# A change to a kernel

A Trainium2 kernel in raw Bass. Each change is traced through the code before it is run; then its result is given, and at the end why.

## The inputs

From the reference program:

~~~python
D_MODEL = 1024
BATCH = 1
SEQ = 128
DEPTH = 1
DEC_BATCH = 1
DEC_SEQ = 512
PAST_LEN = 256
GRID_W = 64
D_MIX = D_MODEL
D_LRU = D_MIX // 2
LRU_BLOCKS = 8
LRU_BW = D_LRU // LRU_BLOCKS
LRU_C = 8.0
CONV_W = 4
CONV_LEFT = 2
D_HGRN = D_MIX - D_LRU
HG_HEADS = 4
HG_DK = D_HGRN // HG_HEADS
HG_DV = D_HGRN // HG_HEADS
CHUNK = 16
N_EXPERTS = 16
EC_CAPACITY_FACTOR = 2
D_EXPERT = D_MODEL
N_MOD = 6
IN_SIZES = (D_LRU, D_LRU, D_HGRN, D_HGRN, D_HGRN, D_HGRN, D_HGRN)
D_IN = sum(IN_SIZES)
EPS = 1e-6
kernel_name = "hybrid_rglru_hgrn2_ec_moe_diffusion_step"
_drawn_inputs = setup_inputs
def setup_inputs(seed: int = 0) -> dict:
    key = jax.random.key(seed)
    ks = jax.random.split(key, 32)
    f32 = jnp.float32
    nrm = lambda k, shape, s: jax.random.normal(k, shape, f32) * s
    u = jax.random.uniform(ks[14], (DEPTH, 2, D_LRU), f32, minval=0.9, maxval=0.999)
    a0 = u ** (1.0 / LRU_C)
    return {
        "x_prompt": nrm(ks[0], (BATCH, SEQ, D_MODEL), 1.0),
        "x_sample": nrm(ks[1], (DEC_BATCH, DEC_SEQ, D_MODEL), 1.0),
        "state_lru": nrm(ks[2], (DEC_BATCH, DEPTH, 2, D_LRU), 0.5),
        "state_hgrn": nrm(ks[3], (DEC_BATCH, DEPTH, 2, HG_HEADS, HG_DK, HG_DV), 0.5),
        "c": nrm(ks[4], (DEC_BATCH, D_MODEL), 1.0),
        "c_ctx": nrm(ks[5], (D_MODEL,), 1.0),
        "w_ada": nrm(ks[6], (DEPTH, D_MODEL, N_MOD * D_MODEL), 0.5 * D_MODEL ** -0.5),
        "b_ada": nrm(ks[7], (DEPTH, N_MOD * D_MODEL), 0.01),
        "norm_mix": 1.0 + nrm(ks[8], (DEPTH, D_MODEL), 0.02),
        "w_in": nrm(ks[9], (DEPTH, D_MODEL, D_IN), D_MODEL ** -0.5),
        "conv_w": nrm(ks[10], (DEPTH, CONV_W, D_LRU), CONV_W ** -0.5),
        "conv_b": nrm(ks[11], (DEPTH, D_LRU), 0.01),
        "lru_wa": nrm(ks[12], (DEPTH, 2, LRU_BLOCKS, LRU_BW, LRU_BW), LRU_BW ** -0.5),
        "lru_ba": nrm(ks[13], (DEPTH, 2, D_LRU), 0.01),
        "lru_wx": nrm(ks[15], (DEPTH, 2, LRU_BLOCKS, LRU_BW, LRU_BW), LRU_BW ** -0.5),
        "lru_bx": nrm(ks[16], (DEPTH, 2, D_LRU), 0.01),
        "lru_lambda": jnp.log(a0) - jnp.log1p(-a0),
        "norm_lru": 1.0 + nrm(ks[17], (DEPTH, D_LRU), 0.02),
        "hgrn_gamma": nrm(ks[18], (2, DEPTH + 1, D_HGRN), 0.5),
        "norm_hgrn": 1.0 + nrm(ks[19], (DEPTH, HG_DV), 0.02),
        "w_out": nrm(ks[20], (DEPTH, D_MIX, D_MODEL), D_MIX ** -0.5),
        "norm_ffn": 1.0 + nrm(ks[21], (DEPTH, D_MODEL), 0.02),
        "w_router": nrm(ks[22], (DEPTH, D_MODEL, N_EXPERTS), D_MODEL ** -0.5),
        "w_gate": nrm(ks[23], (DEPTH, N_EXPERTS, D_MODEL, D_EXPERT), D_MODEL ** -0.5),
        "w_up": nrm(ks[24], (DEPTH, N_EXPERTS, D_MODEL, D_EXPERT), D_MODEL ** -0.5),
        "w_down": nrm(ks[25], (DEPTH, N_EXPERTS, D_EXPERT, D_MODEL), D_EXPERT ** -0.5),
        "norm_final": 1.0 + nrm(ks[26], (D_MODEL,), 0.02),
    }
def setup_inputs(seed=0):
    import zlib
    import numpy as np
    out = dict(_drawn_inputs(seed))
    spreads = {}
    factors = {'state_lru': 4.627,
     'state_hgrn': 8.0,
     'norm_mix': 3.513,
     'lru_ba': 8.0,
     'lru_bx': 8.0,
     'norm_lru': 8.0,
     'norm_hgrn': 8.0,
     'norm_ffn': 7.726,
     'norm_final': 2.785}
    for name, (base, spread) in spreads.items():
        noise = np.random.default_rng([zlib.crc32(name.encode()), seed]).standard_normal(out[name].shape)
        drawn = base * np.exp(spread * noise) if base else spread * noise
        out[name] = __import__('jax').numpy.asarray(drawn.astype(out[name].dtype))
    for name, factor in factors.items():
        out[name] = (out[name] * factor).astype(out[name].dtype)
    return out
~~~

## The kernel

This version passes the check below. Parts that the changes do not touch are left out, as marked.

~~~python
import numpy as np
import concourse.bass as bass
from concourse import mybir
from contextlib import ExitStack
F32 = mybir.dt.float32
I32 = mybir.dt.int32
U32 = mybir.dt.uint32
ALU = mybir.AluOpType
ACT = mybir.ActivationFunctionType
AX = mybir.AxisListType
P = 128
D = 1024
KT = D // P
TS, TP = 512, 128
T = TS + TP
NT = T // P
# ... lines 17 to 19 left out
LT = 4
# ... lines 21 to 26 left out
EPS = 1e-6
SLOTS = 6
# ... lines 29 to 35 left out
AT_ONCE = ("c", "c_ctx", "norm_mix", "norm_ffn")
# ... lines 37 to 39 left out
    ROW0[_name] = _at
    _at += _rows
# ... lines 42 to 48 stand in the diff
for _what, _slot in LOADS:
    SLOT_OF[_what] = (_slot, TURNS[_slot])
    TURNS[_slot] += 1
# ... lines 52 to 59 stand in the diff
FILL += [[(IN_GR, 0), (IN_GR, 1)], [(IN_GR, 2), (IN_GR, 3)]]
HEAD0 = [(IN_Q, 0), (IN_OG, 0), (IN_FF, 0), (IN_FB, 0), (IN_V, 0)]
EARLY = FILL[1].pop(0)
USE = {item: n for n, item in enumerate(HEAD0 + [EARLY] + [item for fill in FILL for item in fill])}
# ... lines 64 to 67 left out
def program(nc, x_prompt, x_sample, state_lru, state_hgrn, c, c_ctx, w_ada, b_ada, norm_mix, w_in,
# ... lines 69 to 75 left out
    with ctx:
# ... lines 77 to 79 left out
        def sem(name):
            return ctx.enter_context(nc.semaphore(name))
        ring = sb("ring", [P, SLOTS, KT, 512])
# ... lines 83 to 90 left out
        ident = sb("ident", [P, P])
# ... lines 92 to 94 left out
        bv = sb("bv", [P, N_MODT])
        mods = sb("mods", [P, N_MODT, 2])
        mix_scale = sb("mix_scale", [P, KT, 2])
# ... lines 98 to 107 left out
        ada_sb = sb("ada_sb", [P, 2 * P])
        eps = sb("eps", [P, 1])
# ... lines 110 to 119 left out
        stat = sb("stat", [P, 4, NT])
# ... lines 121 to 131 left out
        p45, p67 = ps("p45"), ps("p67")
        hT = reg_a[:, :].rearrange("p (k t) -> p k t", k=KT)
        acc = reg_a[:, :].rearrange("p (i d) -> p i d", i=NT)
        yT = reg_b[:, :].rearrange("p (k t) -> p k t", k=KT)
        x_tok = reg_c[:, 0:NT * D].rearrange("p (i d) -> p i d", i=NT)
# ... lines 137 to 180 left out
        which = reg_d[:, 2 * D:2 * D + T]
# ... lines 182 to 204 left out
        hid_s = reg_b[:, 1280:1280 + D]
        hid_p = reg_b[:, 2304:2304 + 512]
        hsT = reg_b[:, 2816:2816 + D].rearrange("p (k n) -> p k n", k=KT)
        hpT = reg_b[:, 3840:3840 + 512].rearrange("p (m q) -> p m q", m=4)
        xg_s = reg_c[:, 0:D]
        xg_p = reg_c[0:32, D:2 * D]
# ... lines 211 to 216 stand in the diff
            if n < 2:
# ... lines 218 to 229 stand in the diff
        loaded = [sem(f"ring_loaded{s}") for s in range(SLOTS)]
        freed = [sem(f"ring_freed{s}") for s in range(SLOTS)]
        pe_cols, pv_done = sem("param_columns"), sem("param_columns_copied")
        cs_done = sem("cond_silu")
        ada_zero, adr_ps, adr_done = sem("mod_sums_zeroed"), sem("mod_rows_in_psum"), sem("mod_rows_copied")
        ada_ps, ada_add, mods_done = sem("mods_turned"), sem("mods_added"), sem("mods_done")
        rows_ps, rows_cp, rows_st = sem("mod_rows_turned"), sem("mod_rows_ready"), sem("mod_rows_stored")
# ... lines 237 to 243 stand in the diff
        gate_ps, gate_in = sem("gate_sums"), sem("gates_sigmoid")
        gates_done, a_done = sem("lru_gates"), sem("lru_decay")
# ... lines 246 to 289 left out
        def cols(name, a=0, b=None):
            n = ROWS_OF[name] if b is None else b
            return pv[:, ROW0[name] + a:ROW0[name] + n]
# ... lines 293 to 304 stand in the diff
                return [(slice(0, T), ap[:, 0:T])]
            return [(slice(0, TS), ap[:, 0:TS][:, ::-1]), (slice(TS, T), ap[:, TS:T][:, ::-1])]
        block = ctx.enter_context(nc.Block())
        @block.sync
        def _(sp_eng):
# ... lines 310 to 316 stand in the diff
                    sp_eng.wait_ge(freed[s], turn)
                src = {"ada": w_ada_v, "in": w_in_v, "out": w_out_v}[kind][:, :, i * 512:(i + 1) * 512]
                sp_eng.dma_start(ring[:, s], src).then_inc(loaded[s], 16)
            with sp_eng.Fori(0, PAIRS) as i:
                for m, kh, e in PAIR_LOADS:
                    s, turn = chunk(m, kh, e)
                    sp_eng.wait_ge(freed[s], i * 2 + turn)
                    wsrc = {"g": w_gate, "u": w_up, "d": w_down}[m][0]
                    src = wsrc[bass.ds(i * 2 + e, 1), kh * 512:(kh + 1) * 512, :]
                    sp_eng.dma_start(wide[:, s], src.rearrange("o (p k) n -> p (o k) n", p=P)).then_inc(loaded[s], 16)
            for e in range(2):
                for kind in range(2):
                    sp_eng.wait_ge(added[e][kind], 16 * (PAIRS - 1))
            for i in range(NT):
                sp_eng.dma_start(acc[:, i, :], sum_rows[i * P:(i + 1) * P, :]).then_inc(back, 16)
            for i in range(NT):
                sp_eng.wait_ge(f_y, i + 1)
                dst = y_sample[0, i * P:(i + 1) * P, :] if i < NT - 1 else y_prompt[0]
                sp_eng.dma_start(dst, acc[:, i, :]).then_inc(y_dma, 16)
            sp_eng.wait_ge(y_dma, NT * 16)
        @block.gpsimd
        def _(pool):
            nc.gpsimd.memset(eps[:, :], EPS).then_inc(s_consts, 1)
            nc.gpsimd.memset(ident[:, :], 0.0).then_inc(pool_step, 1)
            nc.gpsimd.memset(ones[:, :], 1.0).then_inc(s_consts, 1)
            pool.wait_ge(pool_step, 1)
            nc.gpsimd.affine_select(out=ident[:, :], in_=ident[:, :], compare_op=ALU.not_equal, fill=1.0, base=0,
                                    pattern=[[-1, P]], channel_multiplier=1).then_inc(s_consts, 1)
            nc.gpsimd.memset(causal[:, :], 1).then_inc(pool_step, 1)
            pool.wait_ge(pool_step, 2)
            nc.gpsimd.affine_select(out=causal[:, :], in_=causal[:, :], compare_op=ALU.is_ge, fill=0.0, base=0,
                                    pattern=[[1, P]], channel_multiplier=-1).then_inc(s_consts, 1)
            nc.gpsimd.memset(reg_e[:, :], 0.0).then_inc(s_zero, 1)
            pool.wait_ge(s_zero, 1)
            for name, r in ROWS_OF.items():
# ... lines 352 to 358 stand in the diff
                        src = w[0, d].rearrange("(j h) p e -> h p j e", h=2)[hf]
                        at = 64 * (hf ^ g)
                        pool.dma_start(wbd[at:at + 64, g, d, :, 64 * hf:64 * hf + 64], src).then_inc(s_wbd, 16)
# ... lines 362 to 370 stand in the diff
                if u == 0:
                    pool.wait_ge(lru_y, 1)
# ... lines 373 to 393 left out
            def rows_out(i):
# ... lines 395 to 397 left out
                nc.gpsimd.tensor_tensor(in_fours(h_tok[i % 2]), fours(acc[:, i, :]),
                                        stat[:, 3, i:i + 1].unsqueeze(2).unsqueeze(3).to_broadcast([P, 2, 4, P]), ALU.mult).then_inc(pool_step, 1)
# ... lines 400 to 404 left out
            pool.wait_ge(gr_y, LT)
# ... lines 406 to 420 left out
            for half in range(2):
                pool.sem_inc(freed[SLOT_OF[("out", half)][0]], 1)
# ... lines 423 to 426 left out
            for i in range(PAIRS - 1):
# ... lines 428 to 432 left out
                pool.indirect_dma_start(sum_rows, bass.IndirectOffsetOnAxis(row_s[0:CS, i:i + 1], 0), out_s[0:CS, :], None,
                                        compute_op=ALU.add).then_inc(added[0][0], 16)
                pool.wait_ge(added[0][0], 16 * (i + 1))
                pool.indirect_dma_start(sum_rows, bass.IndirectOffsetOnAxis(row_b[:, i:i + 1], 0), out_s[CS:2 * CS, :], None,
                                        compute_op=ALU.add).then_inc(added[1][0], 16)
                pool.wait_ge(out_done, 3 * i + 6)
                pool.indirect_dma_start(sum_rows, bass.IndirectOffsetOnAxis(row_p[0:CP, i:i + 1], 0), out_p[0:CP, :], None,
                                        compute_op=ALU.add).then_inc(added[0][1], 16)
                pool.wait_ge(added[0][1], 16 * (i + 1))
                pool.indirect_dma_start(sum_rows, bass.IndirectOffsetOnAxis(row_b[0:CP, 8 + i:9 + i], 0), out_p[32:32 + CP, :], None,
                                        compute_op=ALU.add).then_inc(added[1][1], 16)
# ... lines 444 to 450 left out
        def _(pe):
            def mm(out, lhsT, rhs, start=True, stop=True, **kw):
# ... lines 453 to 459 stand in the diff
                    pe.wait_ge(gate_in, 3 + n)
                else:
                    pe.wait_ge(empty[n % 2], n // 2)
            def project_sample(item, ks=range(KT)):
# ... lines 464 to 471 left out
            def project_prompt(item):
# ... lines 473 to 476 left out
                for k in range(KT):
                    r = mm(pa[n % 2][:, TS:T], ring[:, s, k, j * P:(j + 1) * P], hT[:, k, TS:T], k == 0, k == KT - 1)
                r.then_inc(full, 1)
                if j == HEADS - 1:
                    pe.wait_ge(full, n + 1)
                    pe.sem_inc(freed[s], 1)
            def project(item):
# ... lines 484 to 494 stand in the diff
                    for q in range(4):
# ... lines 496 to 536 stand in the diff
                        pe.sem_inc(freed[s], 1)
            def gates(j, d):
                n = 4 * j + 2 * d
                pe.wait_ge(conv_done, (2, 4, 7, 8)[j])
                if n == 0:
                    pe.wait_ge(s_wbd, 16 * 9)
                    pe.wait_ge(xr_in, LT)
                elif n == 2:
                    pe.wait_ge(xr_in, LT)
# ... lines 546 to 554 left out
            def lru_sum():
                pe.wait_ge(lsq_done, LT + 1)
                pe.wait_ge(gate_in, 4 * LT)
                mm(p45[:, 0:TS], ones[:, :], sq[0][:, 0:TS])
                mm(p45[:, TS:T], ones[:, :], sq[0][:, TS:T]).then_inc(ln_ps, 1)
                nc.tensor.transpose(p67[0:8, 0:P], lru_last[:, :, :].rearrange("p d j -> p (d j)"), ident[:, :]).then_inc(lst_ps, 1)
            def head_norm(h):
# ... lines 562 to 564 left out
                mm(p45[:, TS:T], ones[:, :], hn[:, TS:T]).then_inc(hn_ps, 1)
# ... lines 566 to 632 left out
            def gate_prompt(a, b):
# ... lines 634 to 640 left out
                if b == LT * KT:
                    r.then_inc(full, 1)
                    pe.wait_ge(full, N_USE + 1)
                    pe.sem_inc(freed[s], 1)
            def y_last(half, ks):
                s = SLOT_OF[("out", half)][0]
                for k in ks:
                    if k == LT and half == 0:
                        pe.wait_ge(empty[0], N_USE // 2 + 1)
                    elif k == 0:
                        pe.wait_ge(gr_y, LT + 1)
# ... lines 652 to 654 left out
            def y_sums(i, a, b):
                m = N_USE + i
                for n in range(a, b):
# ... lines 658 to 666 left out
                    if i == 0 and k < LT:
                        pe.wait_ge(gr_y, k + 1)
                    r = mm(pa[m % 2][:, half * 512:half * 512 + 512], yT[:, k, i * P:(i + 1) * P], ring[:, s, k, :],
                           at == 0, at == KT - 1)
# ... lines 671 to 703 stand in the diff
            project_sample(HEAD0[0], range(0, 4))
# ... lines 705 to 720 left out
            for u in range(UNITS):
# ... lines 722 to 727 left out
                elif u in ADA_UNIT:
                    pe.wait_ge(sc_done, NSC * u)
                if u in ADA_UNIT:
                    ada_sum(ADA_UNIT[u])
# ... lines 732 to 738 stand in the diff
                    for k in range(KT):
                        r = mm(p45[0:NE, 768:770], w_rt[:, k, :], mods[:, 3 * KT + k, :], k == 0, k == KT - 1)
# ... lines 741 to 839 left out
            mm(slots_in_s[0:CS, 16:24], idf_h[1], ident[0:NE, 1:NE:2]).then_inc(slots_ps, 1)
# ... lines 841 to 858 left out
            def add_rows(i):
# ... lines 860 to 862 left out
                for half in range(2):
                    cols = slice(512 * half, 512 * half + 512)
                    pe.wait_ge(out_done, 3 * PAIRS + (1 + half if i < 3 else 3))
                    if i < NT - 1:
                        r = mm(dst[:, cols], which[:, i * P:(i + 1) * P], out_s[:, cols])
                    else:
                        rows = slice(64 * half, 64 * half + 64)
                        r = mm(dst[:, cols], which[rows, TS:T], out_q[rows, :])
                    r.then_inc(oh_ps, 1)
            def pair(i, head, last=False):
# ... lines 873 to 879 stand in the diff
                        k = 4 * kh + k4
                        for q in range(P // SW):
                            rows = slice(q * SW, (q + 1) * SW)
                            w = wide[:, chunk(m, kh, q * SW // CS)[0], k4, cols]
                            r = mm(dst[rows, cols], xT[:, k, rows], w, k == 0, k == KT - 1)
                            if (m, kh, half, k4) == ("u", 1, 1, 3) and q % 2 == 1:
                                r.then_inc(freed[chunk(m, kh, q // 2)[0]], 1)
                    return r
                def prompt_sums(m, kh, xT, dst):
                    for k4 in range(4):
                        k = 4 * kh + k4
                        for q in range(4):
# ... lines 892 to 895 left out
                            if k4 == 3 and half == 1 and (m, kh) != ("u", 1):
                                r.then_inc(freed[s], 1)
# ... lines 898 to 991 left out
        def _(act):
            steps = [0]
            def chain(ins):
                steps[0] += 1
                ins.then_inc(act_step, 1)
                act.wait_ge(act_step, steps[0])
            def A(out, in_, f, **kw):
                return nc.scalar.activation(out, in_, f, **kw)
            for name in AT_ONCE:
                r = ROWS_OF[name]
# ... lines 1002 to 1046 stand in the diff
                    act.wait_ge(pads_zero, 1)
                if j >= 2:
# ... lines 1049 to 1052 left out
                A(xpad[j % 2][:, ns + CONV_LEFT:ns + CONV_LEFT + TP], four[j][:, TS:T], ACT.Copy).then_inc(xr_in, 1)
            for j in range(LT):
                conv_input(j)
            def lru_gates(j):
# ... lines 1057 to 1059 left out
                for d in range(2):
                    for g in range(2):
                        n = 4 * j + 2 * d + g
                        act.wait_ge(gate_ps, n + 1)
                        A((rg, ig)[g][b][d], gate_at(j, d, g)[:, 0:T], ACT.Sigmoid,
                          bias=col(("lru_ba", "lru_bx")[g], 4 * d + j)).then_inc(gate_in, 1)
                if j == 0:
                    act.wait_ge(sp_done, 1)
                for d in range(2):
                    act.wait_ge(gate_in, 4 * j + 2 * d + 1)
                    A(th[b][d], rg[b][d], ACT.Tanh, scale=sp[:, 3, 4 * d + j:4 * d + j + 1]).then_inc(gates_done, 1)
            def lru_exp(j):
                b = j % 2
                act.wait_ge(gates_done, 2 * j + 2)
                for d in range(2):
                    A(rg[b][d], rg[b][d], ACT.Exp, scale=sp[:, 4, 4 * d + j:4 * d + j + 1]).then_inc(a_done, 1)
            def lru_root(j):
                for d in range(2):
                    act.wait_ge(z_done, 2 * j + d + 1)
                    A(th[j % 2][d], th[j % 2][d], ACT.Sqrt).then_inc(sqrt_done, 1)
# ... lines 1080 to 1083 left out
            def projected(item):
# ... lines 1085 to 1087 left out
                src, e = pa[n % 2][:, 0:T], empty[n % 2]
# ... lines 1089 to 1194 left out
            def rows_in(count):
                act.wait_ge(xs_ps, count + 1)
                for k in range(KT // 2, KT):
                    r = A(xsT[:, k, :], p67[:, k * P:(k + 1) * P], ACT.Identity, bias=x_mod[:, 1, 0, k:k + 1],
                          scale=x_mod[:, 0, 0, k:k + 1])
                r.then_inc(xs_done, 1)
            for i in range(NT):
# ... lines 1202 to 1225 left out
                if i == NT - 2:
                    act.wait_ge(full, N_USE + 1)
                    A(gate_p, pa[0][:, 0:LT * P], ACT.Gelu_apprx_tanh).then_inc(empty[0], 1)
            def hidden(i):
# ... lines 1230 to 1233 left out
                s, turn = chunk("g", 1, 1)
                act.wait_ge(freed[s], i * 2 + turn + 1)
                A(in_fours(hid_p), fours(p45[:, 0:512]), ACT.Silu).then_inc(silu_done, 1)
                turned = ((hsT[:, 0:4, :].rearrange("p k n -> p (k n)"), pa[0][:, 0:512]),
                          (hpT.rearrange("p m q -> p (m q)"), pa[0][:, 512:1024]),
                          (hsT[:, 4:8, :].rearrange("p k n -> p (k n)"), p45[:, 0:512]))
                for n, (dst, src) in enumerate(turned):
                    act.wait_ge(ht2_ps, i * 3 + n + 1)
                    A(dst, src, ACT.Copy).then_inc(ht2_done, 1)
# ... lines 1243 to 1247 left out
            for i in range(NT):
# ... lines 1249 to 1251 left out
                A(h_tok[i % 2], acc[:, i, :], ACT.Square, accum_out=stat[:, 0, i:i + 1]).then_inc(f_ss, 1)
                act.wait_ge(f_ss, i + 1)
                A(stat[:, 2, i:i + 1], stat[:, 0, i:i + 1], ACT.Sqrt, bias=eps[:, 0:1], scale=1.0 / D).then_inc(f_std, 1)
        @block.vector
        def _(dve):
            steps = [0]
            def chain(ins):
                steps[0] += 1
                ins.then_inc(dve_step, 1)
                dve.wait_ge(dve_step, steps[0])
            V = nc.vector
# ... lines 1263 to 1312 stand in the diff
            gam = cols("hgrn_gamma").rearrange("p (d l h) -> p d l h", d=2, l=2)
            V.tensor_tensor(dgam[:, :].rearrange("p (d h) -> p d h", d=2), gam[:, :, 0, :], gam[:, :, 1, :],
# ... lines 1315 to 1323 left out
            for n in range(15, 0, -2):
                chain(V.tensor_tensor(acc8, acc8, w2, ALU.mult))
                chain(V.tensor_scalar(acc8, acc8, 1.0 / n, None, ALU.add))
            chain(V.tensor_tensor(acc8, acc8, w, ALU.mult))
            chain(V.tensor_scalar(acc8, acc8, 2.0, None, ALU.mult))
            chain(V.tensor_scalar(sp[:, 5, :], sp[:, 5, :], 0.0, None, ALU.max))
# ... lines 1330 to 1344 stand in the diff
                src_s = xpad[j % 2][:, 0:ns].rearrange("p (r w) -> p r w", r=ROWS)
                src_p = xpad[j % 2][:, ns:XP]
                dst_s = xc[j][:, 0:TS].rearrange("p (r w) -> p r w", r=ROWS)
                dst_p = xc[j][:, TS:T]
# ... lines 1349 to 1374 left out
            def lru_in(j):
                b = j % 2
                if j == 0:
                    dve.wait_ge(conv_done, LT + 2)
# ... lines 1379 to 1440 left out
            for u in range(UNITS):
# ... lines 1442 to 1492 left out
                V.tensor_copy(state_out[:, :], p67[:, 3 * P:4 * P]).then_inc(s_done, 1)
                if u == 5:
                    dve.wait_ge(ada_add, 12)
                    for n, j in ((0, 2), (1, 5)):
                        V.tensor_copy(row_cols[:, n, :, :].rearrange("p g k -> p k g"), mods[:, j * KT:(j + 1) * KT, :])
                    chain(V.tensor_scalar(ffn_scale[:, :, :], mods[:, 4 * KT:5 * KT, :], 1.0, None, ALU.add))
                    chain(V.tensor_tensor(ffn_scale[:, :, :], ffn_scale[:, :, :], cols("norm_ffn").unsqueeze(2).to_broadcast([P, KT, 2]),
                                          ALU.mult))
# ... lines 1501 to 1507 stand in the diff
                    V.tensor_tensor(stack[:, :], stack[:, :], ident[:, 96:96 + NE], ALU.add)
                    V.memset(w_rs[:, :, :, NE:32], 0.0)
                    for g in range(2):
                        r = V.tensor_tensor(w_rs[:, g, :, 0:NE], w_rt[:, :, :], ffn_scale[:, :, g:g + 1].to_broadcast([P, KT, NE]), ALU.mult)
# ... lines 1512 to 1516 left out
                V.copy_predicated(scT[:, 2 * P:T].rearrange("p (n t) -> p n t", n=3), causal3,
                                  p67[:, 640:1024].rearrange("p (n t) -> p n t", n=3)).then_inc(sc_done, 1)
# ... lines 1519 to 1522 left out
                if d == 0:
                    V.tensor_copy(o_sum[:, :], p67[:, 0:T]).then_inc(o_done, 1)
                else:
                    dve.wait_ge(o_done, u)
                    V.tensor_tensor(o_sum[:, 0:TS], o_sum[:, 0:TS], p67[:, 0:TS][:, ::-1], ALU.add)
                    V.tensor_tensor(o_sum[:, TS:T], o_sum[:, TS:T], p67[:, TS:T][:, ::-1], ALU.add).then_inc(o_done, 1)
# ... lines 1529 to 1531 left out
            def residual(i, half):
# ... lines 1533 to 1539 left out
                V.tensor_tensor(acc[:, i, cols_], acc[:, i, cols_], y_tmp[:, cols_], ALU.add).then_inc(acc_done, 1)
# ... lines 1541 to 1568 left out
            def turned(i):
# ... lines 1570 to 1660 left out
            def hidden(i):
# ... lines 1662 to 1664 left out
                for half in range(2):
                    if half == 0:
                        dve.wait_ge(u_ps2, i * 2 + 2)
                    else:
                        s, turn = chunk("u", 1, 1)
# ... lines 1670 to 1675 left out
            with dve.Fori(0, PAIRS - 1) as i:
# ... lines 1677 to 1686 left out
                s, turn = chunk("d", 1, 1)
# ... lines 1688 to 1720 left out
            def add_rows(i):
                src = (pa[0], p67, pa[1], p45, pa[0])[i]
# ... lines 1723 to 1733 left out
            def prompt_out():
                s, turn = chunk("d", 1, 1)
# ... lines 1736 to 1769 left out
~~~

## The check

Each version is built for the chip and then run in the instruction-level simulator with its race detector on. The run must end, and the outputs must be finite and agree with the reference within bounds. A version can fail by a data race, a semaphore race, a deadlock, NaN or inf, wrong values, a read of memory that it has not written, or a refusal by the build. The simulator fills memory that was never written with NaN and refuses most reads of bytes that still belong to an earlier tile.

## Change 1, to the kernel above

~~~diff
--- before.py
+++ after.py
@@ -42,7 +42,7 @@
 N_PARAM = _at
 N_MODT = 6 * KT
 IN_XR, IN_GR, IN_Q, IN_FF, IN_FB, IN_V, IN_OG = range(7)
-LOADS = [(("ada", 0), 0), (("ada", 2), 1), (("in", IN_XR), 4), (("ada", 1), 2), (("ada", 3), 3),
+LOADS = [(("ada", 0), 0), (("in", IN_XR), 4), (("ada", 1), 1), (("ada", 2), 2), (("ada", 3), 3),
          (("in", IN_Q), 5), (("in", IN_OG), 0), (("in", IN_FF), 1), (("in", IN_FB), 2), (("in", IN_V), 3)]
 LOADS += [(("ada", c), 4) for c in range(4, 12)] + [(("in", IN_GR), 4), (("out", 0), 5), (("out", 1), 0)]
 SLOT_OF, TURNS = {}, [0] * SLOTS
@@ -52,8 +52,7 @@
 PAIR_LOADS = [(m, kh, e) for m in "gud" for kh in range(2) for e in range(2)]
 FIRST_SLOT = 1
 SW = 32
-ADA = [0, 2, 1, 3] + list(range(4, 12))
-X_ORDER = [4, 5, 6, 7, 0, 1, 2, 3]
+MIXED = 4
 FILL = []
 for _h in range(1, HEADS):
     FILL += [[(IN_Q, _h), (IN_OG, _h)], [(IN_FF, _h), (IN_FB, _h), (IN_V, _h)]]
@@ -211,6 +210,11 @@
         out_s = reg_c[:, 2 * D:3 * D]
         out_p = reg_c[:, 3 * D:4 * D]
         four = [pa[0], pa[1], p45, p67]
+        def ada_round(at):
+            return at + 1 if at < MIXED else MIXED + (at - MIXED) // 2 + 1
+        def x_at(i, late):
+            n = i if not late else (i - 1) % 6
+            return four[n // 2][:, 512 * (n % 2):512 * (n % 2) + 512]
         def gate_at(j, d, g):
             return four[g if (j, d) == (0, 1) else 2 + g]
         def score_at(n):
@@ -218,12 +222,12 @@
                 return p45[:, 512 * n:512 * n + P]
             return p67[:, 640 + P * (n - 2):640 + P * (n - 1)]
         def ada_at(at, turned):
-            if at < 4:
+            if at < MIXED:
                 a = 512 + 256 * turned + P * (at % 2)
                 return p67[:, a:a + P]
             a = P + 512 * turned + P * (at % 2)
             return p45[:, a:a + P]
-        s_late, pe_late, x_norm_a = sem("late_params_loaded"), sem("late_param_columns"), sem("x_normed_by_act")
+        s_late, pe_late, xr_first = sem("late_params_loaded"), sem("late_param_columns"), sem("first_columns_loaded")
         s_par, s_wbd, s_consts = sem("params_loaded"), sem("gate_weights_loaded"), sem("consts_made")
         s_x = [sem(f"x_loaded{i}") for i in range(NT)]
         s_zero, pads_zero = sem("gate_weights_zeroed"), sem("conv_padding_zeroed")
@@ -237,7 +241,7 @@
         act_step, dve_step, pool_step = sem("act_step"), sem("dve_step"), sem("pool_step")
         x_norm = sem("x_normed")
         rstd_x, ss_x = sem("x_rstd"), sem("x_squares")
-        xt_ps, xt_act, xt_dve, h_late = sem("x_turned"), sem("hT_by_act"), sem("hT_by_dve"), sem("hT_late_half")
+        xt_ps, xt_act, xt_dve, h_mod = sem("x_turned"), sem("hT_by_act"), sem("hT_by_dve"), sem("hT_modulated")
         full = sem("pa_full")
         empty = [sem("pa0_empty"), sem("pa1_empty")]
         xr_ps, xr_in, conv_done = sem("xr_sums"), sem("conv_input"), sem("conv_done")
@@ -293,12 +297,15 @@
         def flat(ap):
             names = "abcdef"[:len(ap.shape)]
             return ap.rearrange(f"{' '.join(names)} -> ({' '.join(names)})") if len(names) > 1 else ap
+        def loaded_by(s, turn):
+            return 16 * (turn + 1 + (s < MIXED))
         def chunk(m, kh, e):
             n = PAIR_LOADS.index((m, kh, e))
             s = (FIRST_SLOT + n) % SLOTS
             return s, TURNS[s] + n // SLOTS
         w_in_v = w_in[0].rearrange("(k p) n -> p k n", p=P)
         w_ada_v = w_ada[0].rearrange("(k p) n -> p k n", p=P)
+        w_mix_v = w_ada[0].rearrange("(k p) (g c n) -> p k g c n", p=P, c=MIXED, n=2 * P)
         w_out_v = w_out[0].rearrange("(k p) n -> p k n", p=P)
         def seq(ap, d):
             if d == 0:
@@ -310,7 +317,20 @@
             for i in range(NT):
                 src = x_sample[0, i * P:(i + 1) * P, :] if i < NT - 1 else x_prompt[0]
                 sp_eng.dma_start(x_tok[:, i, :], src).then_inc(s_x[i], 16)
-            for what, s in LOADS:
+            def mixed(c):
+                s = SLOT_OF[("ada", c)][0]
+                for g in range(2):
+                    sp_eng.dma_start(ring[:, s, :, 2 * P * g:2 * P * g + 2 * P], w_mix_v[:, :, g, c, :]).then_inc(loaded[s], 16)
+            def first_columns(a, b, done):
+                s = SLOT_OF[("in", IN_XR)][0]
+                sp_eng.dma_start(ring[:, s, a:b, :], w_in_v[:, a:b, IN_XR * 512:(IN_XR + 1) * 512]).then_inc(done, 16)
+            mixed(0)
+            first_columns(0, 2, xr_first)
+            mixed(1)
+            first_columns(2, KT, loaded[SLOT_OF[("in", IN_XR)][0]])
+            mixed(2)
+            mixed(3)
+            for what, s in LOADS[1 + MIXED:]:
                 kind, i = what
                 turn = SLOT_OF[what][1]
                 if turn:
@@ -352,7 +372,7 @@
                 if name not in AT_ONCE:
                     at = ROW0[name] - N_ONCE
                     pool.dma_start(lrow[at:at + r, :], flat(params[name]).rearrange("(r q) -> r q", q=P)).then_inc(s_late, 16)
-            pool.wait_ge(loaded[SLOT_OF[("in", IN_XR)][0]], 16)
+            pool.wait_ge(loaded[SLOT_OF[("ada", 2)][0]], loaded_by(SLOT_OF[("ada", 2)][0], 0))
             for g, w in enumerate((lru_wa, lru_wx)):
                 for d in range(2):
                     for hf in range(2):
@@ -362,9 +382,8 @@
             pool.dma_start(w_rt[:, :, :], w_router[0].rearrange("(k p) n -> p k n", p=P)).then_inc(s_wbd, 16)
             pool.wait_ge(lst_done, 1)
             pool.dma_start(flat(new_state_lru).rearrange("(r q) -> r q", q=P), lru_last_r[:, :]).then_inc(st_dma, 16)
-            pool.wait_ge(xt_act, 4)
-            pool.wait_ge(xt_dve, 4)
-            pool.wait_ge(h_late, 1)
+            pool.wait_ge(h_mod, MIXED)
+            pool.wait_ge(xt_dve, NT + MIXED)
             nc.gpsimd.tensor_copy(hT_p[:, :, :], hT[:, :, TS:T]).then_inc(pool_step, 1)
             for u in range(2 * HEADS):
                 h, d = u // 2, u % 2
@@ -453,7 +472,7 @@
                 return nc.tensor.matmul(out, lhsT, rhs, start=start, stop=stop, **kw)
             def wait_load(what):
                 s, turn = SLOT_OF[what]
-                pe.wait_ge(loaded[s], 16 * (turn + 1))
+                pe.wait_ge(loaded[s], loaded_by(s, turn))
                 return s
             def wait_pa(n):
                 if n < 2:
@@ -484,11 +503,11 @@
                 project_sample(item)
                 project_prompt(item)
             def ada_sum(at):
-                s = wait_load(("ada", ADA[at]))
+                s = wait_load(("ada", at))
                 if at == 0:
                     pe.wait_ge(ada_zero, 1)
                     pe.wait_ge(cs_done, 2)
-                elif at % 2 == 0:
+                elif at < MIXED or at % 2 == 0:
                     pe.wait_ge(ada_add, at)
                 dst = ada_at(at, 0)
                 for k in range(KT):
@@ -496,41 +515,41 @@
                         r = mm(dst[32 * q:32 * q + 2, :], cs[:, k, :], ring[:, s, k, q * P:(q + 1) * P], k == 0, k == KT - 1)
                 r.then_inc(freed[s], 1)
             def ada_turn(at):
-                pe.wait_ge(adr_done, at // 2 + 1)
+                pe.wait_ge(adr_done, ada_round(at))
+                if at < MIXED:
+                    nc.tensor.transpose(ada_at(at, 1), ada_sb[:, (at % 2) * P:(at % 2 + 1) * P], ident[:, :]).then_inc(ada_ps, 1)
+                    return
                 for n in range(2):
                     r = nc.tensor.transpose(ada_at(at + n, 1), ada_sb[:, n * P:(n + 1) * P], ident[:, :])
                 r.then_inc(ada_ps, 1)
-            def x_turn(a, b):
-                for n in range(a, b):
-                    k, buf = X_ORDER[n], four[n % 3]
-                    if n >= 3:
-                        pe.wait_ge((xt_act, xt_dve)[(n - 3) % 2], (n - 3) // 2 + 1)
-                    for i in range(NT):
-                        if n == 0:
-                            pe.wait_ge(x_norm if i < 3 else x_norm_a, i % 3 + 1)
-                        r = nc.tensor.transpose(buf[:, i * P:(i + 1) * P], x_tok[:, i, k * P:(k + 1) * P], ident[:, :])
-                    r.then_inc(xt_ps, 1)
-            def xr_sample(j, late):
-                s = wait_load(("in", IN_XR))
-                if late:
-                    pe.wait_ge(h_late, 1)
-                elif j == 2:
-                    pe.wait_ge(xt_dve, 3)
-                elif j < 2:
-                    pe.wait_ge((xt_act, xt_dve)[j], 4)
-                for k in range(4 * late, 4 * late + 4):
-                    if not late and j == 2:
-                        pe.wait_ge((xt_act, xt_dve)[k % 2], 3 + k // 2)
+            def x_turn(i, late):
+                if not late:
+                    pe.wait_ge(x_norm, i + 1)
+                elif i >= 1:
+                    pe.wait_ge(xt_dve, i)
+                for m in range(4):
+                    k = 4 * late + m
+                    r = nc.tensor.transpose(x_at(i, late)[:, m * P:(m + 1) * P], x_tok[:, i, k * P:(k + 1) * P], ident[:, :])
+                r.then_inc(xt_ps, 1)
+            def xr_sample(j, m):
+                s = SLOT_OF[("in", IN_XR)][0]
+                pe.wait_ge(xr_first if m == 0 else loaded[s], 16)
+                pe.wait_ge(h_mod, m + 1)
+                if m == 0:
+                    pe.wait_ge(xt_act, NT)
+                    pe.wait_ge(xt_dve, NT)
+                if j == LT - 1:
+                    pe.wait_ge(pv_done, 2)
+                for k in (2 * m, 2 * m + 1):
                     mm(four[j][:, 0:TS], ring[:, s, k, j * P:(j + 1) * P], hT[:, k, 0:TS], k == 0, k == KT - 1)
-            def xr_prompt(j, late):
+            def xr_prompt(j, ks):
                 s = SLOT_OF[("in", IN_XR)][0]
-                ks = range(4 * late, 4 * late + 4)
                 if j == LT - 1:
-                    pe.wait_ge(ada_add, 4)
-                    ks = range(KT)
+                    pe.wait_ge(ada_add, MIXED)
+                pe.wait_ge(xt_dve, NT + ks[-1] // 2 + 1)
                 for k in ks:
                     r = mm(four[j][:, TS:T], ring[:, s, k, j * P:(j + 1) * P], hT[:, k, TS:T], k == 0, k == KT - 1)
-                if late:
+                if ks[-1] == KT - 1:
                     r.then_inc(xr_ps, 1)
                     if j == LT - 1:
                         pe.wait_ge(xr_ps, LT)
@@ -671,33 +690,49 @@
                     if at == KT - 1:
                         r.then_inc(y_ps, 1)
             pe.wait_ge(s_consts, 3)
+            x_turn(0, 0)
+            x_turn(1, 0)
             pe.wait_ge(s_par, 16 * (len(AT_ONCE) + 1))
             nc.tensor.transpose(p67[:, 0:N_ONCE], prow[0:N_ONCE, 0:P], ident[0:N_ONCE, 0:N_ONCE])
             nc.tensor.transpose(p67[:, P:P + N_MODT], prow[0:N_MODT, P:2 * P], ident[0:N_MODT, 0:N_MODT]).then_inc(pe_cols, 1)
-            x_turn(0, 3)
+            x_turn(2, 0)
+            x_turn(0, 1)
+            x_turn(3, 0)
+            x_turn(1, 1)
+            x_turn(4, 0)
             ada_sum(0)
+            x_turn(2, 1)
+            ada_turn(0)
+            x_turn(3, 1)
+            x_turn(4, 1)
             pe.wait_ge(pv_done, 1)
             pe.wait_ge(s_late, 16 * (len(ROWS_OF) - len(AT_ONCE)))
             nl = N_PARAM - N_ONCE
             nc.tensor.transpose(p67[:, N_ONCE:N_PARAM], lrow[0:nl, :], ident[0:nl, 0:nl]).then_inc(pe_late, 1)
+            for j in range(3):
+                xr_sample(j, 0)
             ada_sum(1)
-            x_turn(3, 5)
-            ada_turn(0)
-            x_turn(5, 8)
-            xr_sample(2, 0)
-            xr_prompt(2, 0)
-            pe.wait_ge(pv_done, 2)
             xr_sample(3, 0)
+            ada_turn(1)
+            for j in range(3):
+                xr_prompt(j, (0, 1))
+            xr_sample(0, 1)
+            xr_sample(1, 1)
             ada_sum(2)
-            xr_sample(0, 0)
+            xr_sample(2, 1)
+            ada_turn(2)
+            xr_sample(3, 1)
+            for j in range(3):
+                xr_prompt(j, (2, 3))
             ada_sum(3)
-            xr_prompt(0, 0)
-            ada_turn(2)
-            xr_sample(1, 0)
-            xr_prompt(1, 0)
-            for j in range(LT):
-                xr_sample(j, 1)
-                xr_prompt(j, 1)
+            xr_sample(0, 2)
+            ada_turn(3)
+            xr_sample(0, 3)
+            xr_prompt(0, range(4, KT))
+            for j in range(1, LT):
+                xr_sample(j, 2)
+                xr_sample(j, 3)
+                xr_prompt(j, range(4, KT) if j < LT - 1 else range(KT))
             gates(0, 0)
             gates(0, 1)
             gates(1, 0)
@@ -732,7 +767,7 @@
                 project_prompt(fill[0])
                 turn_v(u)
                 if u == 6:
-                    pe.wait_ge(mods_done, 3)
+                    pe.wait_ge(mods_done, 5)
                     pe.wait_ge(hlog, u // 2)
                     nc.tensor.transpose(p45[0:64, 896:1024], row_cols[:, :, :, :].rearrange("p n g k -> p (n g k)"),
                                         ident[:, :]).then_inc(rows_ps, 1)
@@ -873,7 +908,7 @@
                 def use(m, kh):
                     for e in range(2):
                         s, turn = chunk(m, kh, e)
-                        pe.wait_ge(loaded[s], i * 32 + 16 * (turn + 1))
+                        pe.wait_ge(loaded[s], i * 32 + loaded_by(s, turn))
                 def sample_sums(m, kh, half, xT, dst, steps=(0, 1, 2, 3)):
                     cols = slice(half * 512, half * 512 + 512)
                     for k4 in steps:
@@ -1002,45 +1037,47 @@
                 act.dma_start(prow[ROW0[name]:ROW0[name] + r, 0:P],
                               flat(params[name]).rearrange("(r q) -> r q", q=P)).then_inc(s_par, 16)
             act.dma_start(prow[0:N_MODT, P:2 * P], b_ada[0].rearrange("(r q) -> r q", q=P)).then_inc(s_par, 16)
+            act.wait_ge(s_consts, 1)
+            A(stat[:, 2, 0:1], eps[:, 0:1], ACT.Sqrt).then_inc(rstd_x, 1)
             for i in range(NT):
                 act.wait_ge(s_x[i], 16)
                 A(yT_rows[:, i, :], x_tok[:, i, :], ACT.Square, accum_out=stat[:, 0, i:i + 1]).then_inc(ss_x, 1)
-            act.wait_ge(rstd_x, 1)
-            A(stat[:, 2, :], stat[:, 1, :], ACT.Sqrt).then_inc(rstd_x, 1)
-            act.wait_ge(rstd_x, 3)
-            for i in range(3, NT):
-                A(x_tok[:, i, :], x_tok[:, i, :], ACT.Identity, scale=stat[:, 3, i:i + 1]).then_inc(x_norm_a, 1)
+                act.wait_ge(ss_x, i + 1)
+                if i == 0:
+                    act.wait_ge(rstd_x, 1)
+                A(stat[:, 2, i:i + 1], stat[:, 0, i:i + 1], ACT.Sqrt, bias=eps[:, 0:1], scale=1.0 / D).then_inc(rstd_x, 1)
             act.wait_ge(pv_done, 1)
             A(cs[:, :, 0], cols("c"), ACT.Silu).then_inc(cs_done, 1)
             A(cs[:, :, 1], cols("c_ctx"), ACT.Silu).then_inc(cs_done, 1)
             def ada_copy(at):
+                if at < MIXED:
+                    s, turn = SLOT_OF[("ada", at)]
+                    act.wait_ge(freed[s], turn + 1)
+                    if at >= 2:
+                        act.wait_ge(ada_ps, at - 1)
+                    A(ada_sb[:, (at % 2) * P:(at % 2 + 1) * P], ada_at(at, 0), ACT.Copy).then_inc(adr_done, 1)
+                    return
                 for n in range(2):
-                    s, turn = SLOT_OF[("ada", ADA[at + n])]
+                    s, turn = SLOT_OF[("ada", at + n)]
                     act.wait_ge(freed[s], turn + 1)
-                if at >= 2:
-                    act.wait_ge(ada_ps, at // 2)
-                src = p67[:, 512:768] if at < 4 else p45[:, P:3 * P]
-                A(ada_sb[:, :], src, ACT.Copy).then_inc(adr_done, 1)
-            def x_copy(n):
-                k, buf = X_ORDER[n], four[n % 3]
-                act.wait_ge(xt_ps, n + 1)
-                if n < 4:
-                    A(hT[:, k, :], buf[:, 0:T], ACT.Copy).then_inc(xt_act, 1)
-                else:
-                    A(hT[:, k, 0:TS], buf[:, 0:TS], ACT.Identity, bias=mods[:, k, 0:1], scale=mix_scale[:, k, 0:1])
-                    A(hT[:, k, TS:T], buf[:, TS:T], ACT.Identity, bias=mods[:, k, 1:2],
-                      scale=mix_scale[:, k, 1:2]).then_inc(xt_act, 1)
-            x_copy(0)
-            x_copy(2)
+                act.wait_ge(ada_ps, ada_round(at) - 1)
+                A(ada_sb[:, :], p45[:, P:3 * P], ACT.Copy).then_inc(adr_done, 1)
+            def x_copy(i, turned):
+                act.wait_ge(xt_ps, turned)
+                A(hT[:, 4:KT, i * P:(i + 1) * P], x_at(i, 1).rearrange("p (k t) -> p k t", k=4), ACT.Copy).then_inc(xt_act, 1)
+            x_copy(0, 4)
+            x_copy(1, 6)
             ada_copy(0)
-            act.wait_ge(mods_done, 1)
-            x_copy(4)
-            x_copy(6)
+            x_copy(2, 8)
+            x_copy(3, 9)
+            x_copy(4, 10)
+            ada_copy(1)
             act.wait_ge(sp_e, 1)
             A(sp[:, 1, :], sp[:, 0, :], ACT.Exp, scale=-1.0).then_inc(sp_e, 1)
             A(lb[:, :], dgam[:, :], ACT.Sigmoid).then_inc(sp_e, 1)
             A(oml[:, :], dgam[:, :], ACT.Sigmoid, scale=-1.0).then_inc(sp_e, 1)
             ada_copy(2)
+            ada_copy(3)
             def conv_input(j):
                 act.wait_ge(xr_ps, j + 1)
                 if j == 0:
@@ -1263,50 +1300,63 @@
             V.memset(p67[:, 512:768], 0.0).then_inc(ada_zero, 1)
             V.memset(xpad[0], 0.0)
             V.memset(xpad[1], 0.0).then_inc(pads_zero, 1)
+            def x_copy(i, turned):
+                dve.wait_ge(xt_ps, turned)
+                V.tensor_copy(hT[:, 0:4, i * P:(i + 1) * P], x_at(i, 0).rearrange("p (k t) -> p k t", k=4)).then_inc(xt_dve, 1)
+            def x_rows(i):
+                dve.wait_ge(rstd_x, i + 2)
+                chain(V.reciprocal(stat[:, 3, i:i + 1], stat[:, 2, i:i + 1]))
+                V.tensor_scalar(x_tok[:, i, :], x_tok[:, i, :], stat[:, 3, i:i + 1], None, ALU.mult).then_inc(x_norm, 1)
+            x_rows(0)
+            x_rows(1)
+            x_copy(0, 1)
+            x_rows(2)
+            x_copy(1, 2)
             dve.wait_ge(pe_cols, 1)
             chain(V.tensor_copy(pv[:, 0:N_ONCE], p67[:, 0:N_ONCE]))
             V.tensor_copy(bv[:, :], p67[:, P:P + N_MODT]).then_inc(pv_done, 1)
-            dve.wait_ge(ss_x, NT)
-            chain(V.tensor_scalar(stat[:, 1, :], stat[:, 0, :], 1.0 / D, EPS, ALU.mult, ALU.add))
-            V.tensor_scalar(stat[:, 1, :], stat[:, 1, :], 1.0, None, ALU.mult).then_inc(rstd_x, 1)
-            dve.wait_ge(rstd_x, 2)
-            V.reciprocal(stat[:, 3, :], stat[:, 2, :]).then_inc(rstd_x, 1)
-            dve.wait_ge(rstd_x, 3)
-            for i in range(3):
-                V.tensor_scalar(x_tok[:, i, :], x_tok[:, i, :], stat[:, 3, i:i + 1], None, ALU.mult).then_inc(x_norm, 1)
-            def modulate(k, src):
-                for g, (a, b) in enumerate(((0, TS), (TS, T))):
-                    r = V.tensor_scalar(hT[:, k, a:b], src[:, a:b], mix_scale[:, k, g:g + 1], mods[:, k, g:g + 1], ALU.mult, ALU.add)
-                return r
-            def x_copy(n):
-                k, buf = X_ORDER[n], four[n % 3]
-                dve.wait_ge(xt_ps, n + 1)
-                if n < 4:
-                    V.tensor_copy(hT[:, k, :], buf[:, 0:T]).then_inc(xt_dve, 1)
-                else:
-                    modulate(k, buf).then_inc(xt_dve, 1)
+            x_rows(3)
+            x_copy(2, 3)
+            x_rows(4)
+            x_copy(3, 5)
+            x_copy(4, 7)
             def ada_bias(at):
-                dve.wait_ge(ada_ps, at // 2 + 1)
+                dve.wait_ge(ada_ps, ada_round(at))
+                if at < MIXED:
+                    for g in range(2):
+                        c = KT * g + 2 * at
+                        r = V.tensor_tensor(mods[:, c:c + 2, :], ada_at(at, 1).rearrange("p (m x) -> p m x", x=32)[:, 2 * g:2 * g + 2, 0:2],
+                                            bv[:, c:c + 2].unsqueeze(2).to_broadcast([P, 2, 2]), ALU.add)
+                    r.then_inc(ada_add, 1)
+                    return
                 for n in range(2):
-                    c = ADA[at + n]
+                    c = at + n
                     V.tensor_tensor(mods[:, 4 * c:4 * c + 4, :], ada_at(at + n, 1).rearrange("p (m x) -> p m x", x=32)[:, :, 0:2],
                                     bv[:, 4 * c:4 * c + 4].unsqueeze(2).to_broadcast([P, 4, 2]), ALU.add).then_inc(ada_add, 1)
-            def scale_cols(half):
-                a, b = 4 * half, 4 * half + 4
+            def mod_cols(at):
+                a, b = 2 * at, 2 * at + 2
+                ada_bias(at)
+                dve.wait_ge(ada_add, at + 1)
                 chain(V.tensor_scalar(mix_scale[:, a:b, :], mods[:, KT + a:KT + b, :], 1.0, None, ALU.add))
                 V.tensor_tensor(mix_scale[:, a:b, :], mix_scale[:, a:b, :],
-                                cols("norm_mix", a, b).unsqueeze(2).to_broadcast([P, 4, 2]), ALU.mult).then_inc(mods_done, 1)
-            x_copy(1)
-            x_copy(3)
-            ada_bias(0)
-            dve.wait_ge(ada_add, 2)
-            scale_cols(0)
-            dve.wait_ge(mods_done, 1)
-            x_copy(5)
-            x_copy(7)
+                                cols("norm_mix", a, b).unsqueeze(2).to_broadcast([P, 2, 2]), ALU.mult).then_inc(mods_done, 1)
+                dve.wait_ge(mods_done, at + 1)
+            def modulate(at, g):
+                t0, t1 = ((0, TS), (TS, T))[g]
+                for k in (2 * at, 2 * at + 1):
+                    r = V.tensor_scalar(hT[:, k, t0:t1], hT[:, k, t0:t1], mix_scale[:, k, g:g + 1], mods[:, k, g:g + 1],
+                                        ALU.mult, ALU.add)
+                r.then_inc((h_mod, xt_dve)[g], 1)
+            mod_cols(0)
+            dve.wait_ge(xt_dve, NT)
+            modulate(0, 0)
+            modulate(0, 1)
             dve.wait_ge(pe_late, 1)
             V.tensor_copy(pv[:, N_ONCE:N_PARAM], p67[:, N_ONCE:N_PARAM]).then_inc(pv_done, 1)
             dve.wait_ge(pv_done, 2)
+            mod_cols(1)
+            modulate(1, 0)
+            modulate(1, 1)
             lam = cols("lru_lambda")
             chain(V.tensor_scalar(sp[:, 5, :], lam, -1.0, None, ALU.mult))
             chain(V.tensor_tensor(sp[:, 0, :], sp[:, 5, :], lam, ALU.max))
@@ -1330,15 +1380,12 @@
             chain(V.tensor_tensor(acc8, acc8, sp[:, 5, :], ALU.add))
             chain(V.tensor_scalar(sp[:, 4, :], acc8, -8.0, None, ALU.mult))
             V.tensor_scalar(sp[:, 3, :], acc8, 8.0, None, ALU.mult).then_inc(sp_done, 1)
-            ada_bias(2)
-            dve.wait_ge(ada_add, 4)
-            scale_cols(1)
-            dve.wait_ge(mods_done, 2)
-            dve.wait_ge(xt_act, 2)
-            dve.wait_ge(xt_dve, 2)
-            for k in range(4, KT):
-                r = modulate(k, hT[:, k, :])
-            r.then_inc(h_late, 1)
+            for at in (2, 3):
+                mod_cols(at)
+                if at == 2:
+                    dve.wait_ge(xt_act, NT)
+                modulate(at, 0)
+                modulate(at, 1)
             def conv(j):
                 dve.wait_ge(xr_in, j + 1)
                 ns = ROWS * (GRID_W + 3)
@@ -1501,7 +1548,7 @@
                     V.tensor_copy(row_cols[:, 2, :, :].rearrange("p g k -> p k g"), ffn_scale[:, :, :])
                     V.tensor_copy(row_cols[:, 3, :, :].rearrange("p g k -> p k g"),
                                   mods[:, 3 * KT:4 * KT, :]).then_inc(mods_done, 1)
-                    dve.wait_ge(mods_done, 3)
+                    dve.wait_ge(mods_done, 5)
                     dve.wait_ge(s_wbd, 16 * 9)
                     chain(V.tensor_tensor(stack[:, :], ident[:, 0:NE], ident[:, 32:32 + NE], ALU.add))
                     chain(V.tensor_tensor(stack[:, :], stack[:, :], ident[:, 64:64 + NE], ALU.add))
~~~

### Trace

1. The diff, in order.
 - Constants: `LOADS` puts ada 0 to 3 in slots 0 to 3 and IN_XR in slot 4. `ADA` and `X_ORDER` go, and `MIXED = 4` comes.
 - Helpers: `ada_round`, `x_at` (banks of pa0, pa1, p45), `ada_at` and `loaded_by`; semaphores `xr_first` and `h_mod` replace `x_norm_a` and `h_late`; the view `w_mix_v` is new.
 - SP: each of `mixed(0..3)` is two DMAs on `loaded[s]`. IN_XR comes as k 0..1 on `xr_first` and k 2..7 on `loaded[4]`.
 - Pool: new waits on `loaded[2]`, `h_mod` and `xt_dve`.
 - PE: per-chunk `ada_sum` and `ada_turn`, token-wise `x_turn`, quarter-wise `xr_sample` and `xr_prompt`, and a new order.
 - ACT: per-row square and root, `ada_copy` per chunk, late-half `x_copy`.
 - DVE: `x_rows`, `x_copy`, `mod_cols`, `modulate`. The `mods_done` waits go from 3 to 5.

2. Load counts. Slots 0..3 receive 2×16 on turn 0 and 16 per turn after that. `16 * (turn + 1 + (s < MIXED))` gives 32 at turn 0 and 48 at turn 1. Slot 4 gives 16 at turn 0, and only the k 2..7 DMA increments `loaded[4]`; ada 4 then makes 32. `LOADS[1 + MIXED:]` starts at IN_Q, so nothing is skipped or loaded twice. Can a wait see a partial pair? The Trainium skill's DMA page warns about two DMAs in flight on one semaphore. Every printed wait on those slots asks for at least 32, the whole pair, and a third DMA first waits `freed[s]` ≥ 1. Expert waits add `i * 32` for two loads per slot per trip, and they use the same offset. Closed.

3. Does the mixed layout hold the right columns? In `(g c n)` n=256 and c=4, so g has 6 values. For g in 0,1 the ring block q=2g+m holds columns 1024g+256c+128m, which is mods index 8g+2c+m. `ada_bias` uses `c = KT * g + 2 * at` and `[:, 2 * g:2 * g + 2, 0:2]`, the same index. `mod_cols(at)` takes `mods[:, KT + a:KT + b, :]` with a=2at, the scale for k=2at and 2at+1. Chunks 0..3 cover columns 0..2047 and chunks 4..11 the rest.

4. Ada counters. `ada_round` gives 1,2,3,4 for at 0..3, then 5 for at 4 and 6 for at 6. `adr_done` and `ada_ps` rise once per mixed chunk and once per later pair, which agrees. `ada_add` rises 1 per mixed chunk and 2 per pair: 4, 6, ..., 12, so `ada_add, at` for at=4 and the wait for 12 both fit. `mods_done` is 4 and then 5, matching both edited waits. Omitted lines cannot be checked for a further wait.

5. Ada buffers in p67. Sums lie at 512 and 640, turned columns at 768 and 896, all in bank 1. Can PE write the bank under a reader? `ada_sum(1)` waits `ada_add` ≥ 1, after the DVE read. `ada_turn(0)` waits `adr_done` ≥ 1, after the ACT read. `ada_copy(1)` waits `freed[1]` ≥ 1. The same triple holds for at 2 and 3. For `ada_sb`, copy 2 waits `ada_ps` ≥ 1, copy 3 waits 2 and copy 4 waits 4. The rows that the sums skip are zero from the DVE memset; `first_mm` clears bits, not data, as the Trainium skill's PSUM page states.

6. Row statistics. ACT waits `s_consts` ≥ 1 for eps, whose memset is the first increment on Pool. It then makes the warm-up root, and `if i == 0` waits `rstd_x` ≥ 1 before rewriting stat[:,2,0]. Each row waits its own `ss_x`. DVE waits `rstd_x` ≥ i+2, which is warm-up plus i+1 rows, and chains the reciprocal before the scale. Is the in-place write of x_tok safe from ACT's Square? The root follows a wait on the square, so it is.

7. x banks. Early i=0..4 use pa0 bank 0, pa0 bank 1, pa1 bank 0, pa1 bank 1 and p45 bank 0. Late i=0 gives (-1)%6=5, p45 bank 1, which is fresh; late i=1..4 reuse early banks 0..3 and wait `xt_dve` ≥ i, exactly the early copy i-1. The xt_ps order is (0,0)1 (1,0)2 (2,0)3 (0,1)4 (3,0)5 (1,1)6 (4,0)7 (2,1)8 (3,1)9 (4,1)10. DVE waits 1,2,3,5,7 and ACT waits 4,6,8,9,10. All match.

8. Modulation. `modulate(0, 0)` follows `dve.wait_ge(xt_dve, NT)`, so k 0..3 have landed. Who writes k 4..7? ACT, and `at == 2` waits `xt_act` ≥ 5. `mod_cols` ends with `dve.wait_ge(mods_done, at + 1)`, covering same-engine reads of mix_scale. bv is read in `ada_bias(0)` after `ada_ps` ≥ 1, which follows cs_done and so ACT's wait on `pv_done`. Closed.

9. xr sums. m=0 waits `xr_first`, h_mod 1, xt_act 5 and xt_dve 5, so every x bank has been read. m≥1 waits `loaded[4]` ≥ 16. Prompt waits are xt_dve 6 for (0,1), 7 for (2,3) and 9 for a last k of 7; `modulate(at, 1)` raises it to 6+at. j=3 writes p67 bank 0 only after `pv_done` 2, and bank 1 only after `ada_add` 4. Are open groups disturbed by another `first_mm`? Samples sit in bank 0 and prompts in bank 1 of each four[j], while the ada work lies in p67 bank 1 before its only prompt group starts. No clear hits an open group. `xr_ps` rises for j = 0..3 in order, each after that j's samples k 4..7.

10. Deadlock walk. DVE reaches `pe_cols` after x_copy(1); PE issues the columns after x_turn(1,0). PE x_turn(3,0) needs x_norm 4, given after the pv copy. `ada_sum(0)` needs cs_done, which needs pv_done 1. ada_turn(0) needs ada_copy(0), which follows xt_ps 6, already issued. `pe_late` precedes xr_sample(3,0), while DVE goes mod_cols(0), modulate, pe_late. ada_turn(1) needs ACT past xt_ps 10, issued. ada_turn(2) needs ACT past `sp_e` 1, which DVE gives after modulate(1,1); that needs only ada_ps 2. ada_sum(3) needs ada_add 3, after ada_turn(2). xr_sample(0,3) needs h_mod 4, after ada_turn(3), just before it. No cycle.

11. Pool's hT_p copy waits h_mod 4 and xt_dve 9; the latter implies xt_act 5 through DVE. Its gate-weight loads wait `loaded[2]` at 32, which is reachable.

12. Weighing. No printed line fails. The riskiest new access is xr_sample on banks that ACT and DVE still drain, closed by `pe.wait_ge(xt_act, NT)` and `pe.wait_ge(xt_dve, NT)`. What remains is an omitted line relying on old counts. The forecast is a pass.

Verdict before the run: it passes the check (chance of passing: 88 in 100).

### Result

The version passed the check.

## Why change 1 passed

A near version failed with a semaphore race:

~~~text
SemaphoreRace: PE (I-593) waits for semaphore $117 ring_loaded4 >= 16, which can be met by SP (I-59) (incremented it to 16) and also by SP (I-62) (incremented it to 32): on hardware the wait may pass after either.
~~~

From that version to this one:

~~~diff
--- before.py
+++ after.py
@@ -228,5 +228,5 @@
             a = P + 512 * turned + P * (at % 2)
             return p45[:, a:a + P]
-        s_late, pe_late, x_norm_a = sem("late_params_loaded"), sem("late_param_columns"), sem("x_normed_by_act")
+        s_late, pe_late, xr_first = sem("late_params_loaded"), sem("late_param_columns"), sem("first_columns_loaded")
         s_par, s_wbd, s_consts = sem("params_loaded"), sem("gate_weights_loaded"), sem("consts_made")
         s_x = [sem(f"x_loaded{i}") for i in range(NT)]
@@ -299,5 +299,5 @@
             return ap.rearrange(f"{' '.join(names)} -> ({' '.join(names)})") if len(names) > 1 else ap
         def loaded_by(s, turn):
-            return 16 * (turn + 1 + (s < SLOTS - 1))
+            return 16 * (turn + 1 + (s < MIXED))
         def chunk(m, kh, e):
             n = PAIR_LOADS.index((m, kh, e))
@@ -322,11 +322,11 @@
                 for g in range(2):
                     sp_eng.dma_start(ring[:, s, :, 2 * P * g:2 * P * g + 2 * P], w_mix_v[:, :, g, c, :]).then_inc(loaded[s], 16)
-            def first_columns(a, b):
+            def first_columns(a, b, done):
                 s = SLOT_OF[("in", IN_XR)][0]
-                sp_eng.dma_start(ring[:, s, a:b, :], w_in_v[:, a:b, IN_XR * 512:(IN_XR + 1) * 512]).then_inc(loaded[s], 16)
+                sp_eng.dma_start(ring[:, s, a:b, :], w_in_v[:, a:b, IN_XR * 512:(IN_XR + 1) * 512]).then_inc(done, 16)
             mixed(0)
-            first_columns(0, 2)
+            first_columns(0, 2, xr_first)
             mixed(1)
-            first_columns(2, KT)
+            first_columns(2, KT, loaded[SLOT_OF[("in", IN_XR)][0]])
             mixed(2)
             mixed(3)
@@ -534,5 +534,5 @@
             def xr_sample(j, m):
                 s = SLOT_OF[("in", IN_XR)][0]
-                pe.wait_ge(loaded[s], 16 * (1 + (m > 0)))
+                pe.wait_ge(xr_first if m == 0 else loaded[s], 16)
                 pe.wait_ge(h_mod, m + 1)
                 if m == 0:
~~~

The place that could most easily have broken is the split load of IN_XR into ring slot 4. The first sums need only k 0 and 1, so PE waits for part of the slot while the rest is still in flight.

In the near version both DMAs did `.then_inc(loaded[s], 16)`, and PE waited `16 * (1 + (m > 0))`. For m = 0 that is 16, which the message says SP (I-59) or SP (I-62) can meet: `ring_loaded4 >= 16`. Likely these are the k 0..1 and k 2..7 DMAs. The Trainium skill's DMA page gives the chip's rule: two DMAs in flight on one semaphore let one fill the other's count, so 16 does not show which bytes landed.

This version keeps it right with `pe.wait_ge(xr_first if m == 0 else loaded[s], 16)`: `xr_first` has a single DMA, and `loaded[4]` gets only the k 2..7 DMA at turn 0. `loaded_by` follows, with `s < MIXED`, so ada 4 in slot 4 waits for 32. Quarters m ≥ 1 also read nothing of k 0..1. Slots 0..3 still share a semaphore between two DMAs, but the printed waits ask for the whole pair, 32.

The trace in hindsight. The forecast was right. Step 2 decided it: it counted slot 4 as one increment at turn 0 and asked whether a wait could see a partial pair, citing the shared-semaphore warning. Step 9 named `xr_first` for m=0. Step 12 called the bank drain the riskiest access, whereas the near run broke at the split load. Step 4 left the omitted lines open for a further `mods_done` wait, and step 12 for old counts; the pass settles both for the simulator. Step 2's claim about later slot reuse rests partly on left-out lines.

To carry over. When one buffer's load is split into several DMAs and a consumer waits for a part of it, check that this part has its own semaphore, or that each increment which a wait on a shared one does not count is ordered after that wait or after the increments it counts, and that later count formulas follow.
